# FFN down projection rewritten as a seven-product 2x2 block scheme, with new weight packing, weight preparation and chunked accumulation into the residual

A Trainium2 kernel in Tile, reviewed for correctness before it was run.

## The reference

~~~python
import math
import jax, jax.numpy as jnp
from jax import lax
import numpy as np
D_MODEL = 1024
BATCH = 1
SEQ = 512
DEPTH = 2
SSD_HEADS = 16
SSD_HEAD_DIM = 64
SSD_INNER = SSD_HEADS * SSD_HEAD_DIM
SSD_GROUPS = 2
SSD_STATE = 128
SSD_CONV = 4
SSD_CHUNK = 128
SSD_CONV_CH = SSD_INNER + 2 * SSD_GROUPS * SSD_STATE
SB_HEADS = 16
SB_HEAD_DIM = 64
SB_INNER = SB_HEADS * SB_HEAD_DIM
SB_BLOCK = 128
HY_SPLITS = [SSD_INNER, SSD_INNER + SSD_CONV_CH, SSD_INNER + SSD_CONV_CH + SSD_HEADS,
             SSD_INNER + SSD_CONV_CH + SSD_HEADS + SB_INNER,
             SSD_INNER + SSD_CONV_CH + SSD_HEADS + 2 * SB_INNER]
HY_IN_COLS = SSD_INNER + SSD_CONV_CH + SSD_HEADS + 3 * SB_INNER
HY_MIX = SSD_INNER + SB_INNER
ML_HEADS = 8
ML_QK_DIM = 64
ML_V_DIM = 128
ML_QK = ML_HEADS * ML_QK_DIM
ML_V = ML_HEADS * ML_V_DIM
ML_CHUNK = 128
ML_GATE_CAP = 15.0
ML_SPLITS = [ML_QK, 2 * ML_QK, 2 * ML_QK + ML_V, 2 * ML_QK + 2 * ML_V,
             2 * ML_QK + 2 * ML_V + ML_HEADS]
ML_IN_COLS = 2 * ML_QK + 2 * ML_V + 2 * ML_HEADS
D_FF = 2816
FFN_CONV = 3
RMS_EPS = 1e-6
N_EVEN = (DEPTH + 1) // 2
N_ODD = DEPTH // 2
kernel_name = "hybrid_ssd_stickbreak_mlstm_convffn"
def rmsnorm(x, w):
    xf = x.astype(jnp.float32)
    y = xf * lax.rsqrt(jnp.mean(xf * xf, axis=-1, keepdims=True) + RMS_EPS)
    return (y * w.astype(jnp.float32)).astype(x.dtype)
def causal_dwconv(x, w, b):
    k_width, ch = w.shape
    y = lax.conv_general_dilated(
        x, w[:, None, :].astype(x.dtype), window_strides=(1,),
        padding=[(k_width - 1, 0)], dimension_numbers=("NWC", "WIO", "NWC"),
        feature_group_count=ch)
    return y + b.astype(x.dtype)
def soft_cap(x, cap):
    return cap * jnp.tanh(x / cap)
def ssd_scan(xh, dt, a, bm, cm):
    bsz, seq, n_heads, p = xh.shape
    g, n = bm.shape[-2:]
    r = n_heads // g
    nc, l = seq // SSD_CHUNK, SSD_CHUNK
    x = (xh * dt[..., None]).reshape(bsz, nc, l, g, r, p)
    da = (dt * a).reshape(bsz, nc, l, g, r)
    bm = bm.reshape(bsz, nc, l, g, n)
    cm = cm.reshape(bsz, nc, l, g, n)
    a_cs = jnp.cumsum(da, axis=2)
    tri = jnp.tril(jnp.ones((l, l), dtype=bool))
    seg = a_cs[:, :, :, None] - a_cs[:, :, None, :]
    decay = jnp.exp(jnp.where(tri[:, :, None, None], seg, -jnp.inf))
    cb = jnp.einsum("bctgn,bcsgn->bctsg", cm, bm)
    y_diag = jnp.einsum("bctsg,bctsgr,bcsgrp->bctgrp", cb, decay, x)
    decay_end = jnp.exp(a_cs[:, :, -1:] - a_cs)
    chunk_states = jnp.einsum("bcsgn,bcsgr,bcsgrp->bcgrpn", bm, decay_end, x)
    chunk_decay = jnp.exp(a_cs[:, :, -1])
    def step(state, inp):
        dec, new = inp
        return dec[..., None, None] * state + new, state
    init = jnp.zeros((bsz, g, r, p, n), x.dtype)
    _, prev = lax.scan(step, init, (jnp.moveaxis(chunk_decay, 1, 0),
                                    jnp.moveaxis(chunk_states, 1, 0)))
    prev = jnp.moveaxis(prev, 0, 1)
    y_off = jnp.einsum("bctgn,bcgrpn,bctgr->bctgrp", cm, prev, jnp.exp(a_cs))
    return (y_diag + y_off).reshape(bsz, seq, n_heads, p)
def stick_breaking(q, k, v):
    bsz, n_heads, seq, dh = q.shape
    scale = dh ** -0.5
    outs = []
    for blk in range(seq // SB_BLOCK):
        t0 = blk * SB_BLOCK
        t1 = t0 + SB_BLOCK
        z = jnp.einsum("bhtd,bhsd->bhts", q[:, :, t0:t1], k[:, :, :t1]).astype(jnp.float32) * scale
        t_pos = t0 + jnp.arange(SB_BLOCK)
        s_pos = jnp.arange(t1)
        causal = s_pos[None, :] < t_pos[:, None]
        log_rem = jnp.where(causal, jax.nn.log_sigmoid(-z), 0.0)
        rem_after = lax.cumsum(log_rem, axis=3, reverse=True) - log_rem
        w = jnp.where(causal, jnp.exp(jax.nn.log_sigmoid(z) + rem_after), 0.0)
        outs.append(jnp.einsum("bhts,bhsd->bhtd", w.astype(v.dtype), v[:, :, :t1]))
    return jnp.concatenate(outs, axis=2)
def mlstm_chunkwise(q, k, v, logi, logf):
    bsz, seq, n_heads, kd = q.shape
    vd = v.shape[-1]
    nc, l = seq // ML_CHUNK, ML_CHUNK
    q = q.reshape(bsz, nc, l, n_heads, kd)
    k = k.reshape(bsz, nc, l, n_heads, kd)
    v = v.reshape(bsz, nc, l, n_heads, vd)
    logi = logi.reshape(bsz, nc, l, n_heads)
    logf = logf.reshape(bsz, nc, l, n_heads)
    b_cs = jnp.cumsum(logf, axis=2)
    g = b_cs[:, :, -1]
    w_end = g[:, :, None] - b_cs + logi
    m_loc = jnp.max(w_end, axis=2)
    e_end = jnp.exp(w_end - m_loc[:, :, None])
    loc_c = jnp.einsum("bcsh,bcshk,bcshv->bchkv", e_end, k, v)
    loc_n = jnp.einsum("bcsh,bcshk->bchk", e_end, k)
    def step(carry, inp):
        c_st, n_st, m_st = carry
        g_c, m_loc_c, lc, ln = inp
        m_new = jnp.maximum(g_c + m_st, m_loc_c)
        a_old = jnp.exp(g_c + m_st - m_new)
        a_loc = jnp.exp(m_loc_c - m_new)
        c_new = a_old[..., None, None] * c_st + a_loc[..., None, None] * lc
        n_new = a_old[..., None] * n_st + a_loc[..., None] * ln
        return (c_new, n_new, m_new), (c_st, n_st, m_st)
    init = (jnp.zeros((bsz, n_heads, kd, vd), q.dtype),
            jnp.zeros((bsz, n_heads, kd), q.dtype),
            jnp.zeros((bsz, n_heads), q.dtype))
    mv = lambda t: jnp.moveaxis(t, 1, 0)
    _, (c_prev, n_prev, m_prev) = lax.scan(step, init, (mv(g), mv(m_loc), mv(loc_c), mv(loc_n)))
    c_prev, n_prev, m_prev = mv(c_prev), mv(n_prev), mv(m_prev)
    bt = jnp.moveaxis(b_cs, 3, 2)
    it = jnp.moveaxis(logi, 3, 2)
    tri = jnp.tril(jnp.ones((l, l), dtype=bool))
    dmat = jnp.where(tri, bt[..., :, None] - bt[..., None, :] + it[..., None, :], -jnp.inf)
    inter = bt + m_prev[..., None]
    m_t = jnp.maximum(inter, jnp.max(dmat, axis=-1))
    sw = jnp.exp(dmat - m_t[..., None]) * jnp.einsum("bcthk,bcshk->bchts", q, k)
    inter_w = jnp.exp(inter - m_t)
    num = (jnp.einsum("bchts,bcshv->bcthv", sw, v)
           + jnp.einsum("bcthk,bchkv->bcthv", q, c_prev) * jnp.moveaxis(inter_w, 2, 3)[..., None])
    den = jnp.sum(sw, axis=-1) + jnp.einsum("bcthk,bchk->bcht", q, n_prev) * inter_w
    denom = jnp.maximum(jnp.abs(den), jnp.exp(-m_t))
    h = num / jnp.moveaxis(denom, 2, 3)[..., None]
    return h.reshape(bsz, seq, n_heads, vd)
def ssd_stickbreak_mixer(h, in_w, conv_w, conv_b, dt_bias, a_log, d_skip, ssd_norm_w,
                         q_norm_w, k_norm_w, out_w):
    bsz, seq, _ = h.shape
    f32 = jnp.float32
    z, xbc, dt_raw, q, k, v = jnp.split(h @ in_w, HY_SPLITS, axis=-1)
    xbc = jax.nn.silu(causal_dwconv(xbc, conv_w, conv_b))
    xs, bm, cm = jnp.split(xbc, [SSD_INNER, SSD_INNER + SSD_GROUPS * SSD_STATE], axis=-1)
    dt = jax.nn.softplus(dt_raw.astype(f32) + dt_bias.astype(f32))
    a = -jnp.exp(a_log.astype(f32))
    xh = xs.reshape(bsz, seq, SSD_HEADS, SSD_HEAD_DIM).astype(f32)
    y = ssd_scan(xh, dt, a,
                 bm.reshape(bsz, seq, SSD_GROUPS, SSD_STATE).astype(f32),
                 cm.reshape(bsz, seq, SSD_GROUPS, SSD_STATE).astype(f32))
    y = (y + xh * d_skip.astype(f32)[:, None]).reshape(bsz, seq, SSD_INNER).astype(h.dtype)
    y_ssd = rmsnorm(y * jax.nn.silu(z), ssd_norm_w)
    heads = lambda t: t.reshape(bsz, seq, SB_HEADS, SB_HEAD_DIM)
    qh = rmsnorm(heads(q), q_norm_w).transpose(0, 2, 1, 3)
    kh = rmsnorm(heads(k), k_norm_w).transpose(0, 2, 1, 3)
    vh = heads(v).transpose(0, 2, 1, 3)
    y_sb = stick_breaking(qh, kh, vh).transpose(0, 2, 1, 3).reshape(bsz, seq, SB_INNER)
    return jnp.concatenate([y_ssd, y_sb], axis=-1) @ out_w
def mlstm_mixer(h, in_w, i_b, f_b, norm_w, out_w):
    bsz, seq, _ = h.shape
    f32 = jnp.float32
    q, k, v, o, i_pre, f_pre = jnp.split(h @ in_w, ML_SPLITS, axis=-1)
    q = q.reshape(bsz, seq, ML_HEADS, ML_QK_DIM).astype(f32) * (ML_QK_DIM ** -0.5)
    k = k.reshape(bsz, seq, ML_HEADS, ML_QK_DIM).astype(f32)
    v = v.reshape(bsz, seq, ML_HEADS, ML_V_DIM).astype(f32)
    logi = soft_cap(i_pre.astype(f32) + i_b.astype(f32), ML_GATE_CAP)
    logf = jax.nn.log_sigmoid(soft_cap(f_pre.astype(f32) + f_b.astype(f32), ML_GATE_CAP))
    hm = mlstm_chunkwise(q, k, v, logi, logf)
    hm = rmsnorm(hm, norm_w.reshape(ML_HEADS, ML_V_DIM)).reshape(bsz, seq, ML_V).astype(h.dtype)
    return (hm * jax.nn.sigmoid(o)) @ out_w
def conv_ffn(h, up_w, conv_w, conv_b, down_w):
    u = causal_dwconv(h @ up_w, conv_w, conv_b)
    gate, val = jnp.split(u, 2, axis=-1)
    return (jax.nn.silu(gate) * val) @ down_w
def setup_inputs(seed: int = 0) -> dict:
    key = jax.random.key(seed)
    ks = jax.random.split(key, 24)
    f32 = jnp.float32
    nrm = lambda kk, shape, s: jax.random.normal(kk, shape, f32) * s
    dt0 = jnp.exp(jax.random.uniform(ks[5], (N_EVEN, SSD_HEADS), f32, math.log(1e-3), math.log(1e-1)))
    return {
        "x": nrm(ks[0], (BATCH, SEQ, D_MODEL), 1.0),
        "norm_w": 1.0 + nrm(ks[1], (DEPTH, 2, D_MODEL), 0.02),
        "hy_in_w": nrm(ks[2], (N_EVEN, D_MODEL, HY_IN_COLS), D_MODEL ** -0.5),
        "ssd_conv_w": nrm(ks[3], (N_EVEN, SSD_CONV, SSD_CONV_CH), SSD_CONV ** -0.5),
        "ssd_conv_b": nrm(ks[4], (N_EVEN, SSD_CONV_CH), 0.02),
        "ssd_dt_bias": dt0 + jnp.log(-jnp.expm1(-dt0)),
        "ssd_a_log": jnp.log(jax.random.uniform(ks[6], (N_EVEN, SSD_HEADS), f32, 1.0, 16.0)),
        "ssd_d": 1.0 + nrm(ks[7], (N_EVEN, SSD_HEADS), 0.02),
        "ssd_norm_w": 1.0 + nrm(ks[8], (N_EVEN, SSD_INNER), 0.02),
        "sb_q_norm_w": 1.0 + nrm(ks[9], (N_EVEN, SB_HEAD_DIM), 0.02),
        "sb_k_norm_w": 1.0 + nrm(ks[10], (N_EVEN, SB_HEAD_DIM), 0.02),
        "hy_out_w": nrm(ks[11], (N_EVEN, HY_MIX, D_MODEL), HY_MIX ** -0.5),
        "ml_in_w": nrm(ks[12], (N_ODD, D_MODEL, ML_IN_COLS), D_MODEL ** -0.5),
        "ml_i_b": nrm(ks[13], (N_ODD, ML_HEADS), 0.01),
        "ml_f_b": jnp.linspace(3.0, 6.0, ML_HEADS, dtype=f32) + nrm(ks[14], (N_ODD, ML_HEADS), 0.02),
        "ml_norm_w": 1.0 + nrm(ks[15], (N_ODD, ML_V), 0.02),
        "ml_out_w": nrm(ks[16], (N_ODD, ML_V, D_MODEL), ML_V ** -0.5),
        "ffn_up_w": nrm(ks[17], (DEPTH, D_MODEL, 2 * D_FF), D_MODEL ** -0.5),
        "ffn_conv_w": nrm(ks[18], (DEPTH, FFN_CONV, 2 * D_FF), FFN_CONV ** -0.5),
        "ffn_conv_b": nrm(ks[19], (DEPTH, 2 * D_FF), 0.02),
        "ffn_down_w": nrm(ks[20], (DEPTH, D_FF, D_MODEL), D_FF ** -0.5),
    }
def reference(x, norm_w, hy_in_w, ssd_conv_w, ssd_conv_b, ssd_dt_bias, ssd_a_log, ssd_d,
              ssd_norm_w, sb_q_norm_w, sb_k_norm_w, hy_out_w, ml_in_w, ml_i_b, ml_f_b,
              ml_norm_w, ml_out_w, ffn_up_w, ffn_conv_w, ffn_conv_b, ffn_down_w):
    h = x
    for layer in range(DEPTH):
        j = layer // 2
        hn = rmsnorm(h, norm_w[layer, 0])
        if layer % 2 == 0:
            h = h + ssd_stickbreak_mixer(hn, hy_in_w[j], ssd_conv_w[j], ssd_conv_b[j],
                                         ssd_dt_bias[j], ssd_a_log[j], ssd_d[j], ssd_norm_w[j],
                                         sb_q_norm_w[j], sb_k_norm_w[j], hy_out_w[j])
        else:
            h = h + mlstm_mixer(hn, ml_in_w[j], ml_i_b[j], ml_f_b[j], ml_norm_w[j], ml_out_w[j])
        h = h + conv_ffn(rmsnorm(h, norm_w[layer, 1]), ffn_up_w[layer], ffn_conv_w[layer],
                         ffn_conv_b[layer], ffn_down_w[layer])
    return h
_drawn_inputs = setup_inputs
def setup_inputs(seed=0):
    import zlib
    import numpy as np
    out = dict(_drawn_inputs(seed))
    spreads = {}
    factors = {'ssd_conv_b': 2.804,
     'ssd_d': 6.142,
     'ssd_norm_w': 4.189,
     'sb_q_norm_w': 8.0,
     'sb_k_norm_w': 8.0,
     'ml_i_b': 8.0,
     'ml_norm_w': 7.594,
     'ffn_conv_b': 3.175}
    for name, (base, spread) in spreads.items():
        noise = np.random.default_rng([zlib.crc32(name.encode()), seed]).standard_normal(out[name].shape)
        drawn = base * np.exp(spread * noise) if base else spread * noise
        out[name] = __import__('jax').numpy.asarray(drawn.astype(out[name].dtype))
    for name, factor in factors.items():
        out[name] = (out[name] * factor).astype(out[name].dtype)
    return out
~~~

## The kernel before

This version passed the check below.

Parts that the change does not touch are left out, as marked.

~~~python
import heapq
import math
import re
import numpy as np
import concourse.bass as bass
import concourse.tile as tile
from concourse import mybir
F32 = mybir.dt.float32
F32R = mybir.dt.float32r
AF = mybir.ActivationFunctionType
ALU = mybir.AluOpType
AX = mybir.AxisListType
PSUM = bass.MemoryType.PSUM
P = 128
T = 512
NB = 4
KD = 8
EPS = 1e-6
FF = 22
def _feat(w):
    k, n = w.shape
    return list(w.reshape(k // P, P, n // P, P).transpose(2, 1, 0, 3))
def _tok(w):
    return list(w.reshape(4, 2, P, -1).transpose(0, 2, 1, 3))
def _units(i):
    hy, ml = i["hy_in_w"][0], i["ml_in_w"][0]
    u = []
    qw, kw, vw = hy[:, 2576:3600], hy[:, 3600:4624], hy[:, 4624:5648]
    xbc, z = _feat(hy[:, 1024:2560]), _feat(hy[:, 0:1024])
    wo = i["hy_out_w"][0]
    oa, ob = _feat(wo[:1024]), _feat(wo[1024:])
    for kind, n in [x for _, xs in L0_PLAN for x in xs]:
        if kind == "xbc":
            u.append(xbc[n])
        elif kind == "kqv":
            c = slice(P * n, P * n + P)
            dt = hy[:, 2560:2576] if n == 0 else hy[:, 0:0]
            m = np.concatenate([kw[:, c], qw[:, c], vw[:, c], dt], axis=1)
            u += _tok(m) if n else list(m.reshape(KD, P, -1))
        elif kind == "z":
            u.append(z[n])
        elif kind == "a":
            u.append(oa[n])
    u += ob
    u += _ffn_units(i, 0)
    q, k, v, o = _feat(ml[:, 0:512]), _feat(ml[:, 512:1024]), ml[:, 1024:2048], _feat(ml[:, 2048:3072])
    for kind, n in L1_ORDER:
        if kind == "q":
            u.append(q[n])
        elif kind == "k":
            u.append(k[n])
        elif kind == "v":
            if n:
                u += _tok(v[:, 512:1024])
            else:
                for c in range(2):
                    u += _tok(np.concatenate([v[:, 256 * c : 256 * c + 256], ml[:, 3072 + 8 * c : 3080 + 8 * c]], axis=1))
        elif kind == "o":
            u.append(o[n])
    u += _feat(i["ml_out_w"][0])
    u += _ffn_units(i, 1)
    return u
def _ffn_units(i, l):
    u = []
    up = _feat(i["ffn_up_w"][l])
    for j in range(FF):
        u += [up[j], up[FF + j]]
    dn = i["ffn_down_w"][l]
    parts = [_feat(dn[a:b]) for a, b in DOWN]
    for c in range(8):
        u += [p[c] for p in parts]
    return u
DOWN = [(0, 1024), (1024, 2048), (2048, 2816)]
X = lambda kind, *ns: [(kind, n) for n in ns]
L0_PLAN = [
    (None, X("kqv", 0) + X("xbc", 1, 2, 0, 8, 10, 3)),
    (("ssd", 0), X("xbc", 9, 4)),
    (("ssd", 1), X("kqv", 1) + X("xbc", 5, 7) + X("z", 0) + X("xbc", 11)),
    (("ssd", 2), X("xbc", 6) + X("z", 3)),
    (("ssd", 3), X("kqv", 2) + X("z", 2, 1)),
    (("att", 0), X("kqv", 3)),
    (("att", 1), X("kqv", 4) + X("z", 4)),
    (("att", 2), X("kqv", 5)),
    (("att", 3), X("s", 2) + X("kqv", 6) + X("z", 7) + X("s", 0, 1) + X("z", 5, 6) + X("s", 3, 4, 5, 6, 7)),
    (("att", 4), X("a", 0) + X("kqv", 7)),
    (("att", 6), X("a", 1, 2)),
    (("att", 5), X("a", 3, 4)),
    (("att", 7), X("a", 5, 6, 7) + X("b", 0, 1)),
]
STEPS = {"ssd": 10, "att": 6, "kqv": 6}
L1_ORDER = X("v", 0) + X("k", 0) + X("q", 0) + X("k", 1) + X("q", 1) + X("k", 2) + X("q", 2) + X("k", 3) + X("q", 3) + X("v", 1)
for _n in range(4):
    L1_ORDER += X("o", _n) + X("y", _n)
L1_ORDER += X("o", 4, 5, 6, 7)
L1_CUTS = 5, 10, 14
OUT_SPLIT = 3
B_PAIRS = 6
WARM = 9
# ... lines 99 to 105 left out
C_ID, C_TRI, C_SCAN, C_ONE, C_N = 0, 128, 256, 768, 896
def _params(i):
    cols, off = [], {}
    def add(name, a):
        off[name] = sum(c.shape[1] for c in cols)
        cols.append(a)
    col = lambda v: np.asarray(v).reshape(-1, P).T
    for l in range(2):
        for n in range(2):
# ... lines 115 to 120 left out
    add("wq", col(np.tile(i["sb_q_norm_w"][0], 2)))
    add("wk", col(np.tile(i["sb_k_norm_w"][0], 2)))
# ... lines 123 to 127 left out
    rows = np.concatenate([i["ssd_dt_bias"][0], i["ssd_a_log"][0], i["ml_i_b"][0], i["ml_f_b"][0]])
    add("rows", np.broadcast_to(rows[None, :], (P, rows.size)))
    return np.ascontiguousarray(np.concatenate(cols, axis=1)), off
class View:
    def __init__(self, base, shape, chain=()):
        self.base, self.shape, self.chain = base, tuple(shape), chain
    def _then(self, shape, method, *args, **kw):
        return View(self.base, shape, self.chain + ((method, args, kw),))
    def __getitem__(self, idx):
        idx = idx if isinstance(idx, tuple) else (idx,)
# ... lines 138 to 143 left out
        return self._then(shape, "__getitem__", idx if len(idx) > 1 else idx[0])
    def rearrange(self, pattern, **sizes):
        side = lambda t: [x.strip("()").split() for x in re.findall(r"\([^)]*\)|\S+", t)]
        left, right = (side(t) for t in pattern.split("->"))
# ... lines 148 to 165 left out
class VTile:
    def __init__(self, pool, shape, dt, tag, name, bufs):
        self.pool, self.shape, self.dt, self.tag, self.name, self.bufs = pool, shape, dt, tag, name, bufs
        self.psum = pool.space == PSUM
        self.made = None
    def real(self):
        if self.made is None:
            kw = {"tag": self.tag, "bufs": self.bufs} if self.tag else {}
            self.made = self.pool.real.tile(list(self.shape), self.dt, name=self.name, **kw)
        return self.made
class Pool:
    def __init__(self, real, bufs, space=None):
        self.real, self.bufs, self.space = real, bufs, space
    def tile(self, shape, dt, tag=None, name=None, bufs=None):
        t = VTile(self, tuple(shape), dt, tag, name, bufs or self.bufs)
        return View(t, shape)
class Call:
    __slots__ = ("engine", "method", "args", "kw", "outs", "ins", "cost", "func", "i", "preds", "succs", "left", "ready")
class Engine:
    def __init__(self, rec, name):
        self.rec, self.name = rec, name
    def __getattr__(self, method):
        return lambda *args, **kw: self.rec.add(self.name, method, args, kw)
LATENCY = {("scalar", "vector"): 131, ("vector", "scalar"): 128, ("vector", "vector"): 127, ("scalar", "scalar"): 140,
           ("scalar", "tensor"): 270, ("vector", "tensor"): 202, ("tensor", "scalar"): 197, ("tensor", "vector"): 197}
SLACK = 200
SAME_TABLE = 60
TABLES = {AF.Exp: 1, AF.Tanh: 1, AF.Sigmoid: 2, AF.Silu: 3}
class Recorder:
    def __init__(self):
        self.calls = []
        for e in ("tensor", "vector", "scalar", "gpsimd", "sync"):
            setattr(self, e, Engine(self, e))
    def add(self, engine, method, args, kw):
        c = Call()
        c.engine, c.method, c.args, c.kw, c.i = engine, method, args, kw, len(self.calls)
        views = [a for a in args if isinstance(a, View)] + [a for a in kw.values() if isinstance(a, View)]
        c.outs, c.ins = views[:1], views[1:]
        c.func = next((a for a in args if a in TABLES), None) if method == "activation" else None
        c.cost = self.cost(c)
        self.calls.append(c)
    @staticmethod
    def cost(c):
        out = c.outs[0]
        n = math.prod(out.shape[1:])
        psum = any(isinstance(v.base, VTile) and v.base.psum for v in c.ins)
        if c.engine == "tensor":
            m = c.ins[0].shape[-1]
            if c.method == "transpose":
                return max(109, 2.5 + n / 1.2)
            if c.ins[0].base.dt == F32R:
                return max(n / 2.4 + 2.5, m * 0.84)
            return max(4 * n / 2.4 + 5, 3.4 * m)
        if c.engine == "vector":
            rate = 0.52 if c.method == "tensor_scalar" and not psum else 1.042
            if c.method == "reciprocal":
                rate = 6.2
            if c.method == "tensor_reduce":
                n = math.prod(c.ins[0].shape[1:])
            return 69 + rate * n + (60 if c.method == "scalar_tensor_tensor" and n > 200 else 0)
        if c.engine == "scalar":
            ptr = sum(isinstance(c.kw.get(k), View) for k in ("bias", "scale"))
            return (52 if psum else 94) + 0.833 * n + 93.5 * ptr
        if c.engine == "sync":
            return math.prod(out.shape) * 4 / 360.0
        return 60 + 2.0 * n
    def order(self):
        calls = self.calls
        writer, readers, uses, first = {}, {}, {}, {}
        for c in calls:
            preds = {}
            for v in c.ins + c.outs:
                t = v.base
                if not isinstance(t, VTile):
                    continue
                first.setdefault(t, c)
                uses.setdefault(t, set()).add(c.i)
                if t in writer:
                    preds[writer[t]] = True
            ins = [v.base for v in c.ins if isinstance(v.base, VTile)]
            outs = [v.base for v in c.outs if isinstance(v.base, VTile)]
            for t in outs:
                for r in readers.get(t, ()):
                    preds.setdefault(r, False)
            for t in ins:
                readers.setdefault(t, []).append(c.i)
# ... lines 252 to 254 left out
            c.preds, c.succs, c.ready = preds, [], 0.0
            c.left = len(preds)
            for p in preds:
                calls[p].succs.append(c.i)
        turn, count, freed, waiting, needs = {}, {}, {}, {}, {}
        for t, c in sorted(first.items(), key=lambda x: x[1].i):
            key = (t.pool, t.tag)
            if t.tag:
                turn[t] = count.get(key, 0)
                count[key] = turn[t] + 1
                needs.setdefault(c.i, []).append(t)
        remaining = {t: len(u) for t, u in uses.items()}
        engines = ("tensor", "vector", "scalar", "gpsimd", "sync")
        free = dict.fromkeys(engines, 0.0)
        soon = {e: [] for e in engines}
        now = {e: [] for e in engines}
        table, done, result = None, {}, []
        def offer(c):
            for t in needs.get(c.i, ()):
                key = (t.pool, t.tag)
                f = freed.setdefault(key, [])
                k = turn[t] - t.bufs
                if k >= len(f):
                    waiting.setdefault((key, k), []).append(c)
                    return
                if k >= 0:
                    c.ready = max(c.ready, f[k] + 100)
            heapq.heappush(soon[c.engine], (c.ready, c.i))
        for c in calls:
            if c.left == 0:
                offer(c)
        while len(result) < len(calls):
            best = None
            for e in engines:
                while soon[e] and soon[e][0][0] <= free[e]:
                    heapq.heappush(now[e], heapq.heappop(soon[e])[1])
                if now[e]:
                    start = free[e]
                elif soon[e]:
                    start = soon[e][0][0]
                else:
                    continue
                if best is None or start < best[0]:
                    best = (start, e)
            assert best is not None, "no call can be issued"
            start, e = best
            if now[e]:
                i = now[e][0]
                if e == "scalar" and TABLES.get(calls[i].func, table) != table:
                    same = [j for j in now[e] if TABLES.get(calls[j].func, table) == table and j < i + SAME_TABLE]
                    i = min(same, default=i)
                now[e].remove(i)
                heapq.heapify(now[e])
            else:
                i = heapq.heappop(soon[e])[1]
            c = calls[i]
            cost = c.cost
            if e == "scalar" and TABLES.get(c.func, table) != table:
                table = TABLES[c.func]
                cost += 1283
            end = start + cost
            free[e] = end if e != "sync" else start + max(cost, 100)
            if e == "sync":
                end = start + 2000 + cost
            done[i] = end
            result.append((start, i))
            for j in c.succs:
                d = calls[j]
                raw = d.preds[i]
                lag = LATENCY.get((e, d.engine), 150) + SLACK if e != d.engine else LATENCY.get((e, e), 150) if raw else 0
                if e == d.engine == "tensor":
                    lag = 0
                d.ready = max(d.ready, end + lag)
                d.left -= 1
                if d.left == 0:
                    offer(d)
            for t in {v.base for v in c.ins + c.outs if isinstance(v.base, VTile) and v.base.tag}:
                remaining[t] -= 1
                if remaining[t] == 0:
                    key = (t.pool, t.tag)
                    f = freed.setdefault(key, [])
                    f.append(end)
                    for d in waiting.pop((key, len(f) - 1), ()):
                        offer(d)
        self.length, self.starts = max(done.values()), result
        return [i for _, i in result]
    def issue(self, nc):
        for i in self.order():
            c = self.calls[i]
            r = lambda a: a.real() if isinstance(a, View) else a
            getattr(getattr(nc, c.engine), c.method)(*(r(a) for a in c.args), **{k: r(v) for k, v in c.kw.items()})
W_BUFS = 5
RAW_BUFS = 2
SLOTS = 71
SLOT = 520
class Net:
    def __init__(self, tc, pools, xT, w, sizes, pp, off, cc, out):
        self.nc = Recorder()
        self.const, self.wp, self.slots, self.small, self.psp, self.dram = pools
        self.xT, self.out = View(xT, xT.shape), View(out, out.shape)
        self.off = off
        self.w, self.sizes = View(w, w.shape), sizes
        self.wpos, self.wi = 0, 0
        self.wq = []
        self.n = 0
        nc = self.nc
        c = self.const.tile([P, C_N], F32, name="cc")
        self.cc, self.cc_src = c, View(cc, cc.shape)
        self.pp = self.const.tile([P, pp.shape[1]], F32, name="pp")
        self.pp_src = View(pp, pp.shape)
        self.ones_r = self.const.tile([P, 2], F32R, name="ones_r")
        self.ident, self.tri, self.ones = c[:, 0:P], c[:, P : 2 * P], c[:, C_ONE : C_ONE + P]
        self.scan_mask = c[:, C_SCAN : C_SCAN + T]
    def name(self, s):
        self.n += 1
        return f"{s}_{self.n}"
    def slot(self, s="s", dt=F32, n=T):
        return self.slots.tile([P, SLOT], dt, tag="slot", name=self.name(s))[:, 0:n]
    def sm(self, s="m", n=64, dt=F32, tag="sm", bufs=None):
        t = self.small.tile([P, 64], dt, tag=tag, name=self.name(s))
        return t[:, 0:n]
    def ps(self, tag="pj"):
        pool = "proj" if tag == "pj" else "work"
        return self.psp.tile([P, T], F32, tag=pool, name=self.name(tag))
    def param(self, name, n=0, w=1):
        o = self.off[name] + n
        return self.pp[:, o : o + w]
    def load_unit(self, tile):
        n = self.sizes[self.wi]
        src = self.w[self.wpos : self.wpos + P * n].rearrange("(p n) -> p n", p=P)
        self.wpos += P * n
        self.wi += 1
        self.nc.sync.dma_start(tile[:, 0:n], src)
        return tile[:, 0:n]
    def prefetch(self, held=0):
        nc = self.nc
        while self.wi < len(self.sizes) and len(self.wq) + held < W_BUFS:
            raw = self.load_unit(self.wp.tile([P, 1024], F32, tag="raw", bufs=RAW_BUFS, name=self.name("raw")))
            n = raw.shape[-1]
            hi = self.wp.tile([P, 1024], F32R, tag="hi", bufs=W_BUFS, name=self.name("hi"))[:, 0:n]
            lo = self.wp.tile([P, 1024], F32R, tag="lo", bufs=W_BUFS, name=self.name("lo"))[:, 0:n]
            nc.scalar.copy(hi, raw)
            nc.vector.tensor_tensor(lo, raw, hi.bitcast(F32), op=ALU.subtract)
            self.wq.append((hi, lo))
    def unit(self, held=0):
        self.prefetch(held)
        u = self.wq.pop(0)
        self.prefetch(held + 1)
        return u
    def mm3(self, ps, a, b, start, stop):
        mm = self.nc.tensor.matmul
        mm(ps, a[0], b[0], start=start, stop=False)
        mm(ps, a[0], b[1], start=False, stop=False)
        mm(ps, a[1], b[0], start=False, stop=stop)
    def split(self, src, s="x", n=T):
        hi, lo = self.slot(s + "h", F32R, n), self.slot(s + "l", F32R, n)
        self.nc.scalar.copy(hi, src)
        self.nc.vector.tensor_tensor(lo, src, hi.bitcast(F32), op=ALU.subtract)
        return hi, lo
    def split_scaled(self, src, scale, s="x", n=T):
        hi, lo = self.slot(s + "h", F32R, n), self.slot(s + "l", F32R, n)
        self.nc.scalar.activation(hi, src, AF.Copy, scale=scale)
        self.nc.vector.scalar_tensor_tensor(lo, src, scale, hi.bitcast(F32), op0=ALU.mult, op1=ALU.subtract)
        return hi, lo
    def transpose(self, out, in_):
        k = in_.shape[0]
        self.nc.tensor.transpose(out, in_, self.ident[0:k, 0:k])
    def feat(self, ps, xs, u=None, start=True, stop=True, tiles=None):
        hi, lo = u or self.unit()
        k = hi.shape[-1] // P
        for j in tiles or range(k):
            c = slice(j * P, (j + 1) * P)
            self.mm3(ps, (hi[:, c], lo[:, c]), xs[j], start and j == 0, stop and j == k - 1)
    def tok_units(self):
        ws = []
        for j in range(4):
            hi, lo = self.unit(held=j)
            n = hi.shape[-1] // 2
            ws += [(hi[:, c], lo[:, c]) for c in (slice(0, n), slice(n, 2 * n))]
        return ws
    def tok_block(self, ps, xs, ws, tb):
        t = slice(tb * P, (tb + 1) * P)
        n = ws[0][0].shape[-1]
        for k in range(KD):
            self.mm3(ps[:, 0:n], (xs[k][0][:, t], xs[k][1][:, t]), ws[k], k == 0, k == KD - 1)
    def rsqrt(self, y, x, n):
        v, I32 = self.nc.vector, mybir.dt.int32
# ... lines 442 to 445 left out
        for _ in range(3):
            v.tensor_tensor(b, y, y, op=ALU.mult)
            v.tensor_tensor(b, b, m, op=ALU.mult)
            v.scalar_tensor_tensor(y, b, 1.5, y, op0=ALU.add, op1=ALU.mult)
    def sumsq_add(self, acc, src, first):
        if first:
            self.nc.scalar.activation(acc, src, AF.Square)
            return
        sq = self.slot("sq")
        self.nc.scalar.activation(sq, src, AF.Square)
        self.nc.vector.tensor_tensor(acc, acc, sq, op=ALU.add)
    def rstd(self, acc, nfeat):
        nc = self.nc
        ps = self.ps("tt")
        parts = self.split(acc, "acc")
        for tb in range(NB):
            for j, p in enumerate(parts):
                nc.tensor.matmul(ps[:, 2 * tb : 2 * tb + 2], p[:, tb * P : (tb + 1) * P], self.ones_r, start=j == 0, stop=j == 1)
        var, r = self.sm("var", 4, tag="keep"), self.sm("rstd", 4, tag="keep")
        nc.vector.tensor_scalar(var, ps[:, 0 : 2 * NB : 2], 1.0 / nfeat, EPS, op0=ALU.mult, op1=ALU.add)
        nc.gpsimd.tensor_tensor(r, var, self.mhalf[:, 0:NB], op=ALU.pow)
        rep, pb, rb = self.slot("rep"), self.ps("tt"), self.slot("rb")
        nc.vector.tensor_copy(self.v3(rep, NB), r.unsqueeze(2).broadcast_to([P, NB, P]))
        for tb in range(NB):
            self.transpose(pb[:, tb * P : (tb + 1) * P], rep[:, tb * P : (tb + 1) * P])
        nc.scalar.copy(rb, pb)
        return var, r, rb
    def norm(self, h, wname, xs=None):
# ... lines 474 to 496 left out
    def ssd_gates(self, x):
# ... lines 498 to 525 left out
        self.acs = self.dram.tile([16, T], F32, name="acsd")
# ... lines 527 to 554 left out
    def ssd_quad(self, q, xs, cs, bt, cb):
# ... lines 556 to 594 left out
        for k in range(2):
# ... lines 596 to 618 left out
            yield
    def z_tile(self, xs, rb, n, y, acc, first):
        nc = self.nc
        ps = self.ps()
# ... lines 623 to 629 left out
    def kqv(self, xs, ev, r, pr, dt=None, ws=None):
# ... lines 631 to 633 left out
        V = [self.slot("V", F32R), self.slot("V", F32R)]
# ... lines 635 to 667 left out
        KL, K, Q = [], [], []
# ... lines 669 to 682 left out
    def sb_pair(self, pr):
        nc = self.nc
        K, KL, Q, V = self.kqv_of[pr]
        yt, yl = self.slot("ysb"), self.slot("ysl")
        self.ysb[pr] = yt
        for e in range(2):
# ... lines 689 to 691 left out
            for seg in ((0, 1), (2,), (3,)):
# ... lines 693 to 717 left out
                for keys in ((0, 1),) if t0 == 0 else ((0, 1), (2, 3)):
# ... lines 719 to 726 left out
                    wh, wl = self.split(pt[:, 0:n], "wT", n)
                    def product(j, lo):
                        k, tb0, a, b = spans[j]
                        v = V[k // 2][:, (k % 2) * 256 + e * P : (k % 2) * 256 + (e + 1) * P]
# ... lines 731 to 741 left out
    def ml_gates(self, x):
# ... lines 743 to 775 left out
        self.mrow = self.dram.tile([8, T], F32, name="mrow")
# ... lines 777 to 795 left out
    def ml_k(self, xs, rb, n):
# ... lines 797 to 800 left out
        KL, K = [], []
# ... lines 802 to 811 left out
    def ml_q(self, xs, rb, n):
# ... lines 813 to 817 left out
        for e in range(2):
# ... lines 819 to 822 left out
            self.mq[n].append(qs)
    def ml_v(self, xs, r, half, gates=None):
        nc = self.nc
        self.mv[half] = [[None, None] for _ in range(NB)]
# ... lines 827 to 847 left out
    def ml_core(self, half):
        nc, v = self.nc, self.nc.vector
        V = self.mv[half]
        hc = lambda ap, c, n=4: ap[:, c * 8 + half * 4 : c * 8 + half * 4 + n]
        sws = []
        for hh in range(4):
# ... lines 854 to 856 left out
            E = self.slot("E")
# ... lines 858 to 882 left out
        for c in range(NB):
# ... lines 884 to 902 left out
            if c < 3:
                new = self.slot("C", n=260)
                for j in range(2):
                    pst = self.ps("yy")
                    kc = slice(j * P, (j + 1) * P)
                    self.mm3(self.v3(pst[:, 0:260], 2), (kws[c][0][:, kc], kws[c][1][:, kc]), (V[c][j][:, :, 0], V[c][j][:, :, 1]), True, True)
                    for par in range(2):
                        rows = slice(par * 64, par * 64 + 64)
                        o = new[rows, j * 130 : j * 130 + 130]
                        if c == 0:
                            nc.scalar.copy(o, pst[rows, par * 130 : par * 130 + 130])
                        else:
                            hh = 2 * j + par
# ... lines 916 to 918 left out
                for par in range(2):
                    own, other = slice(par * 64, par * 64 + 64), slice(64 - par * 64, P - par * 64)
                    t, tl = self.slot("Ch", F32R, 260), self.slot("Cl", F32R, 260)
                    nc.scalar.copy(t[own], C[own])
                    nc.scalar.copy(t[other], C[own])
                    for to in (own, other):
                        v.tensor_tensor(tl[to], C[own], t[own].bitcast(F32), op=ALU.subtract)
                    Ch.append(t)
                    Cl.append(tl)
            r, ss, f = self.sm("r", 4), self.sm("ss", 4), self.sm("f", 4)
            v.scalar_tensor_tensor(r, n3[:, :, 128], -1.0, n3[:, :, 128], op0=ALU.mult, op1=ALU.max)
            v.tensor_tensor(r, r, hc(self.emt, c), op=ALU.max)
            v.reciprocal(r, r)
            sq = self.slot("sq")
            nc.scalar.activation(self.v3(sq, 4), n3[:, :, 0:128], AF.Square)
            v.tensor_reduce(ss, self.v3(sq, 4), axis=AX.X, op=ALU.add)
            v.tensor_tensor(ss, ss, r, op=ALU.mult)
            v.tensor_tensor(ss, ss, r, op=ALU.mult)
            v.tensor_scalar(ss, ss, 1.0 / 128, EPS, op0=ALU.mult, op1=ALU.add)
            nc.gpsimd.tensor_tensor(f, ss, self.mhalf[:, 0:4], op=ALU.pow)
            v.tensor_tensor(f, f, r, op=ALU.mult)
            hm = self.slot("hm")
            v.tensor_tensor(self.v3(hm, 4), n3[:, :, 0:128], f.unsqueeze(2).broadcast_to([P, 4, P]), op=ALU.mult)
            outs.append(hm)
            yield
        self.hm[half] = outs
    def ml_o(self, xs, rb, n):
        nc = self.nc
        ps = self.ps()
        self.feat(ps, xs)
        o = self.slot("o")
        nc.vector.tensor_tensor(o, ps, rb, op=ALU.mult)
        nc.scalar.activation(o, o, AF.Sigmoid)
        self.so[n] = o
    def ml_y(self, h):
        nc = self.nc
        half, hh = h // 4, h % 4
        pt = self.ps("tt")
        for c in range(NB):
            self.transpose(pt[:, c * P : (c + 1) * P], self.hm[half][c][:, hh * P : (hh + 1) * P])
        y = self.so[h]
        nc.vector.scalar_tensor_tensor(y, pt, self.param("mn", h), y, op0=ALU.mult, op1=ALU.mult)
        return self.split(y, "my")
    def ffn(self, l, h, last):
        nc = self.nc
        xs, _, _, rb = self.norm(h, f"nw{l}1")
        ss = []
        for j in range(FF):
            cc = []
            for part in range(2):
                n = j + part * FF
                ps = self.ps(("pj", "zz", "yy")[self.n % 3])
                self.feat(ps, xs)
                u, c = self.slot("u"), self.slot("c")
                nc.vector.tensor_tensor(u, ps, rb, op=ALU.mult)
                nc.scalar.activation(c, u, AF.Identity, scale=self.param(f"fw{l}2", n), bias=self.param(f"fb{l}", n))
                for d in (1, 2):
                    nc.vector.scalar_tensor_tensor(c[:, d:T], u[:, 0 : T - d], self.param(f"fw{l}{2 - d}", n), c[:, d:T],
                                                   op0=ALU.mult, op1=ALU.add)
                cc.append(c)
            nc.scalar.activation(cc[0], cc[0], AF.Silu)
            nc.vector.tensor_tensor(cc[1], cc[0], cc[1], op=ALU.mult)
            ss.append(self.split(cc[1], "s"))
        for c in range(8):
            ps = self.ps(("pj", "zz", "yy", "tt")[c % 4])
            k0 = 0
            for a, b in DOWN:
                k1 = k0 + (b - a) // P
                self.feat(ps, ss[k0:k1], start=k0 == 0, stop=k1 == FF)
                k0 = k1
            nc.vector.tensor_tensor(h[c], ps, h[c], op=ALU.add)
            if last:
                nc.sync.dma_start(self.out[c], h[c])
    def load_x(self, a=0, b=KD):
        h = []
        for k in range(a, b):
            t = self.slot("h")
            self.nc.sync.dma_start(t, self.xT[k])
            h.append(t)
        return h
    def run(self):
        nc = self.nc
        self.mhalf = self.const.tile([P, 8], F32, name="mhalf")
        nc.vector.memset(self.mhalf, -0.5)
        warm = self.slot("warm", F32R)
        nc.gpsimd.memset(warm.bitcast(F32), 0.0)
        ps = self.ps()
        for k in range(WARM):
            nc.tensor.matmul(ps, warm[:, 0:P], warm, start=True, stop=True)
        nc.sync.dma_start(self.pp, self.pp_src)
        h, raw = [], []
        for k in range(KD):
            h += self.load_x(k, k + 1)
            raw.append(self.load_unit(self.slot("w0")))
        nc.sync.dma_start(self.cc, self.cc_src)
        xs, w0 = [], []
        for k in range(KD):
            xs.append(self.split_scaled(h[k], self.param("nw00", k), "xn"))
            w0.append(self.split(raw[k], "w0", raw[k].shape[-1]))
        del raw
        nc.scalar.copy(self.ones_r, self.ones[:, 0:2])
        self.wqk = self.const.tile([P, 1], F32, name="wqk")
        nc.vector.scalar_tensor_tensor(self.wqk, self.param("wq"), 0.125, self.param("wk"), op0=ALU.mult, op1=ALU.mult)
        xs, var, r, rb = self.norm(h, "nw00", xs)
        del h
# ... lines 1024 to 1026 left out
        xt, S = {}, {}
        def item(kind, n):
            if kind == "xbc":
                xt[n] = self.xbc_tile(xs, rb, n)
                if n >= 10:
                    S["bc", n - 10] = self.ssd_bc(xt.pop(n - 2), xt.pop(n))
                yield
            elif kind == "kqv":
                dt = self.sm("dtx") if n == 0 else None
                for k, _ in enumerate(self.kqv(xs, ev, r, n, dt, w0 if n == 0 else None)):
                    if n == 0 and k == NB - 1:
                        self.ssd_gates(dt)
                    yield
            elif kind == "ssd":
                yield from self.ssd_quad(n, (xt[2 * n], xt[2 * n + 1]), *S["bc", n // 2])
            elif kind == "att":
                yield from self.sb_pair(n)
            elif kind == "z":
                if "acc" not in S:
                    S["acc"] = self.slot("zacc")
                    S["first"] = n
                self.z_tile(xs, rb, n, xt[n], S["acc"], n == S["first"])
                yield
            elif kind == "s":
                S[n] = self.split_scaled(xt.pop(n), self.param("sn", n), "ys")
                yield
# ... lines 1053 to 1091 left out
        def mproj(a, b):
            for kind, n in L1_ORDER[a:b]:
# ... lines 1094 to 1096 left out
                elif kind == "q":
                    self.ml_q(xs, rb, n)
                    yield
                elif kind == "v":
                    gates = None if n else self.sm("gates", 64)
                    yield from self.ml_v(xs, r, n, gates)
                    if n == 0:
                        self.ml_gates(gates)
                elif kind == "o":
                    self.ml_o(xs, rb, n)
                    yield
                else:
                    ys[n] = self.ml_y(n)
                    yield
        ys = {}
        a, b, c = L1_CUTS
        cost = lambda a, b: sum(4 if x[0] == "v" else 1 for x in L1_ORDER[a:b])
        drain(mproj(0, a))
        weave(self.ml_core(0), 9, mproj(a, b), cost(a, b))
        weave(self.ml_core(1), 9, mproj(b, c), cost(b, c))
        drain(mproj(c, len(L1_ORDER)))
        begun = []
        for k in range(8):
            if k not in ys:
                ys[k] = self.ml_y(k)
            if k == 3:
                for c in range(OUT_SPLIT):
                    begun.append((self.ps(), self.unit(held=c)))
                    self.feat(begun[c][0], ys, begun[c][1], tiles=range(4))
        for c in range(8):
            if c < OUT_SPLIT:
                ps, u = begun[c]
                self.feat(ps, ys, u, tiles=range(4, 8))
            else:
                ps = self.ps(("pj", "zz", "yy", "tt")[c % 4])
                self.feat(ps, ys)
            nc.vector.tensor_tensor(h[c], ps, h[c], op=ALU.add)
        self.ffn(1, h, True)
def drain(g):
    for _ in g:
        pass
def weave(a, na, b, nb):
    ia = ib = 0
    while a is not None or b is not None:
        if a is not None and (b is None or ia * nb <= ib * na):
            ia += 1
            if next(a, "end") == "end":
                a = None
        else:
            ib += 1
            if next(b, "end") == "end":
                b = None
def build(tc, xT, w, sizes, pp, off, cc, out):
    with tc.tile_pool(name="const", bufs=1) as const, tc.tile_pool(name="wp", bufs=1) as wp, \
            tc.tile_pool(name="slots", bufs=SLOTS) as slots, tc.tile_pool(name="small", bufs=12) as small, \
            tc.tile_pool(name="psp", bufs=4, space=PSUM) as psp, tc.tile_pool(name="dram", bufs=1, space=bass.MemoryType.DRAM) as dram:
        pools = Pool(const, 1), Pool(wp, 1), Pool(slots, SLOTS), Pool(small, 12), Pool(psp, 4, PSUM), Pool(dram, 1)
        net = Net(tc, pools, xT, w, sizes, pp, off, cc, out)
        net.run()
        with tc.manual_schedule():
            net.nc.issue(tc.nc)
        return net.nc
def prepare(inputs):
    i = {k: np.asarray(v) for k, v in inputs.items()}
    units = _units(i)
    sizes = [u.size // P for u in units]
    w = np.concatenate([u.reshape(-1) for u in units])
    pp, off = _params(i)
    xT = np.ascontiguousarray(i["x"][0].T).reshape(KD, P, T)
    return {"xT": xT, "w": w, "pp": pp, "cc": _consts()}, sizes, off
def kernel(**inputs):
    import concourse.bacc as bacc
    from concourse.bass_utils import run_bass_kernel_spmd
    arrays, sizes, off = prepare(inputs)
    nc = bacc.Bacc("TRN2", target_bir_lowering=False, num_devices=1)
    aps = {k: nc.dram_tensor(f"in_{k}", a.shape, F32, kind="ExternalInput").ap() for k, a in arrays.items()}
    out = nc.dram_tensor("out_h", (KD, P, T), F32, kind="ExternalOutput").ap()
    with tile.TileContext(nc) as tc:
        build(tc, aps["xT"], aps["w"], sizes, aps["pp"], off, aps["cc"], out)
    res = run_bass_kernel_spmd(nc, [{f"in_{k}": a for k, a in arrays.items()}], core_ids=[0])
    got = np.asarray(res.results[0]["out_h"])
    return np.ascontiguousarray(got.reshape(KD * P, T).T)[None]
~~~

## The change

The down projection of both FFN layers is the target. Its first 20 input tiles are grouped in pairs, and the token axis is split in half, so each 2x2 by 2x2 block product takes seven multiplications instead of eight (Winograd's form). Weight sums are formed on chip as the weights stream in. Part of the low-half computation moves to GpSimd accumulating DMAs, which relieves VectorE. Each chunk's result is added to the residual as soon as its activations exist, and the last two input tiles keep the ordinary path.

~~~diff
--- before.py
+++ after.py
@@ -62,16 +62,24 @@
     return u
 def _ffn_units(i, l):
     u = []
     up = _feat(i["ffn_up_w"][l])
-    for j in range(FF):
-        u += [up[j], up[FF + j]]
     dn = i["ffn_down_w"][l]
-    parts = [_feat(dn[a:b]) for a, b in DOWN]
-    for c in range(8):
-        u += [p[c] for p in parts]
+    for kind, n in FFN_PLAN:
+        if kind == "up":
+            u += [up[n], up[FF + n]]
+        elif kind == "down":
+            a, b = CHUNKS[n]
+            t = dn[a * P : b * P].reshape((b - a) // 2, 2, P, 4, 2, P).transpose(3, 2, 4, 1, 0, 5)
+            u += [x.reshape(P, 4, (b - a) // 2, P) for x in t]
+        else:
+            t = dn[REST * P :].reshape(FF - REST, P, 8, P).transpose(1, 2, 0, 3)
+            u += [t[:, 4 * k : 4 * k + 4].reshape(P, -1, P) for k in range(2)]
     return u
-DOWN = [(0, 1024), (1024, 2048), (2048, 2816)]
+CHUNKS = [(0, 8), (8, 16), (16, 20)]
+REST = 20
+FFN_PLAN = [("up", j) for j in range(9)] + [("down", 0)] + [("up", j) for j in range(9, 17)] + [("down", 1)]
+FFN_PLAN += [("up", j) for j in range(17, FF)] + [("down", 2), ("rest", 0)]
 X = lambda kind, *ns: [(kind, n) for n in ns]
 L0_PLAN = [
     (None, X("kqv", 0) + X("xbc", 1, 2, 0, 8, 10, 3)),
     (("ssd", 0), X("xbc", 9, 4)),
@@ -225,8 +233,10 @@
             return 69 + rate * n + (60 if c.method == "scalar_tensor_tensor" and n > 200 else 0)
         if c.engine == "scalar":
             ptr = sum(isinstance(c.kw.get(k), View) for k in ("bias", "scale"))
             return (52 if psum else 94) + 0.833 * n + 93.5 * ptr
+        if c.engine == "gpsimd" and c.method == "dma_start":
+            return 1000
         if c.engine == "sync":
             return math.prod(out.shape) * 4 / 360.0
         return 60 + 2.0 * n
     def order(self):
@@ -315,8 +325,10 @@
             end = start + cost
             free[e] = end if e != "sync" else start + max(cost, 100)
             if e == "sync":
                 end = start + 2000 + cost
+            elif c.method == "dma_start":
+                end = start + 6000
             done[i] = end
             result.append((start, i))
             for j in c.succs:
                 d = calls[j]
@@ -354,9 +366,9 @@
         self.xT, self.out = View(xT, xT.shape), View(out, out.shape)
         self.off = off
         self.w, self.sizes = View(w, w.shape), sizes
         self.wpos, self.wi = 0, 0
-        self.wq = []
+        self.wq, self.wtiles = [], self.weight_tiles()
         self.n = 0
         nc = self.nc
         c = self.const.tile([P, C_N], F32, name="cc")
         self.cc, self.cc_src = c, View(cc, cc.shape)
@@ -378,35 +390,80 @@
         return self.psp.tile([P, T], F32, tag=pool, name=self.name(tag))
     def param(self, name, n=0, w=1):
         o = self.off[name] + n
         return self.pp[:, o : o + w]
-    def load_unit(self, tile):
-        n = self.sizes[self.wi]
+    def next_unit(self):
+        n = self.sizes[self.wi][0]
         src = self.w[self.wpos : self.wpos + P * n].rearrange("(p n) -> p n", p=P)
         self.wpos += P * n
         self.wi += 1
-        self.nc.sync.dma_start(tile[:, 0:n], src)
-        return tile[:, 0:n]
+        return src
+    def load_unit(self, tile):
+        src = self.next_unit()
+        tile = tile[:, 0 : src.shape[-1]]
+        self.nc.sync.dma_start(tile, src)
+        return tile
+    def raw_tile(self):
+        return self.wp.tile([P, 1024], F32, tag="raw", bufs=RAW_BUFS, name=self.name("raw"))
+    def split_weights(self, parts, srcs={}):
+        hi, lo = (self.wp.tile([P, 1024], F32R, tag=t, bufs=W_BUFS, name=self.name(t)) for t in ("hi", "lo"))
+        a = 0
+        for p in parts:
+            s = slice(a, a + p.shape[-1])
+            self.nc.scalar.copy(hi[:, s], p)
+            if p in srcs:
+                self.nc.scalar.activation(lo[:, s], hi[:, s].bitcast(F32), AF.Copy, scale=-1.0)
+                self.nc.gpsimd.dma_start(lo[:, s], srcs[p], accum_op=ALU.add)
+            else:
+                self.nc.vector.tensor_tensor(lo[:, s], p, hi[:, s].bitcast(F32), op=ALU.subtract)
+            a = s.stop
+        return hi[:, 0:a], lo[:, 0:a]
+    def weight_tiles(self):
+        v = self.nc.vector
+        while self.wi < len(self.sizes):
+            n, blocks = self.sizes[self.wi]
+            if not blocks:
+                yield self.split_weights([self.load_unit(self.raw_tile())])
+                continue
+            src, kb, raws = self.next_unit(), n // 4, []
+            for a in range(0, n, 1024):
+                raws.append(self.raw_tile())
+                self.nc.sync.dma_start(raws[-1], src[:, a : a + 1024])
+            per = 1024 // kb
+            w = lambda i, m=1: raws[i // per][:, i % per * kb : (i % per + m) * kb]
+            w12, w22 = w(0, 2), w(3)
+            srcs = {w12: src[:, 0 : 2 * kb], w22: src[:, 3 * kb : n]}
+            tile = lambda s: self.slot(s, n=kb)
+            p1, p2 = tile("P1"), tile("P2")
+            if per == 2:
+                yield self.split_weights([w12], srcs)
+            v.tensor_tensor(p1, w(2), w(3), op=ALU.add)
+            v.tensor_tensor(p2, p1, w(0), op=ALU.add)
+            yield self.split_weights([p2, p1] if per == 2 else [w12, p2, p1], srcs)
+            p3, p4 = tile("P3"), tile("P4")
+            v.tensor_tensor(p3, w(0), w(2), op=ALU.add)
+            v.tensor_tensor(p4, p2, w(1), op=ALU.add)
+            if per == 2:
+                yield self.split_weights([p3, p4])
+                yield self.split_weights([w22], srcs)
+            else:
+                yield self.split_weights([p3, p4, w22], srcs)
     def prefetch(self, held=0):
-        nc = self.nc
-        while self.wi < len(self.sizes) and len(self.wq) + held < W_BUFS:
-            raw = self.load_unit(self.wp.tile([P, 1024], F32, tag="raw", bufs=RAW_BUFS, name=self.name("raw")))
-            n = raw.shape[-1]
-            hi = self.wp.tile([P, 1024], F32R, tag="hi", bufs=W_BUFS, name=self.name("hi"))[:, 0:n]
-            lo = self.wp.tile([P, 1024], F32R, tag="lo", bufs=W_BUFS, name=self.name("lo"))[:, 0:n]
-            nc.scalar.copy(hi, raw)
-            nc.vector.tensor_tensor(lo, raw, hi.bitcast(F32), op=ALU.subtract)
-            self.wq.append((hi, lo))
+        while len(self.wq) + held < W_BUFS:
+            u = next(self.wtiles, None)
+            if u is None:
+                return
+            self.wq.append(u)
     def unit(self, held=0):
         self.prefetch(held)
         u = self.wq.pop(0)
         self.prefetch(held + 1)
         return u
-    def mm3(self, ps, a, b, start, stop):
+    def mm3(self, ps, a, b, start, stop, **kw):
         mm = self.nc.tensor.matmul
-        mm(ps, a[0], b[0], start=start, stop=False)
-        mm(ps, a[0], b[1], start=False, stop=False)
-        mm(ps, a[1], b[0], start=False, stop=stop)
+        mm(ps, a[0], b[0], start=start, stop=False, **kw)
+        mm(ps, a[0], b[1], start=False, stop=False, **kw)
+        mm(ps, a[1], b[0], start=False, stop=stop, **kw)
     def split(self, src, s="x", n=T):
         hi, lo = self.slot(s + "h", F32R, n), self.slot(s + "l", F32R, n)
         self.nc.scalar.copy(hi, src)
         self.nc.vector.tensor_tensor(lo, src, hi.bitcast(F32), op=ALU.subtract)
@@ -961,10 +1018,18 @@
         return self.split(y, "my")
     def ffn(self, l, h, last):
         nc = self.nc
         xs, _, _, rb = self.norm(h, f"nw{l}1")
-        ss = []
-        for j in range(FF):
+        pairs, ss, first = {}, [], None
+        for kind, j in FFN_PLAN:
+            if kind == "down":
+                a, b = CHUNKS[j]
+                for c in range(4):
+                    self.down_blocks([pairs[k] for k in range(a // 2, b // 2)], h, c)
+                continue
+            if kind == "rest":
+                self.down_rest(ss, h, last)
+                continue
             cc = []
             for part in range(2):
                 n = j + part * FF
                 ps = self.ps(("pj", "zz", "yy")[self.n % 3])
@@ -977,16 +1042,70 @@
                                                    op0=ALU.mult, op1=ALU.add)
                 cc.append(c)
             nc.scalar.activation(cc[0], cc[0], AF.Silu)
             nc.vector.tensor_tensor(cc[1], cc[0], cc[1], op=ALU.mult)
-            ss.append(self.split(cc[1], "s"))
+            if j >= REST:
+                ss.append(self.split(cc[1], "s"))
+            elif j % 2:
+                pairs[j // 2] = self.token_sums(first, cc[1])
+            else:
+                first = cc[1]
+    def token_sums(self, c1, c2):
+        v = self.nc.vector
+        a, b = slice(0, T // 2), slice(T // 2, T)
+        t = self.slot("B11", F32R)
+        self.nc.scalar.copy(t[:, a], c1[:, a])
+        v.tensor_tensor(t[:, b], c1[:, a], t[:, a].bitcast(F32), op=ALU.subtract)
+        s2 = self.split(c2, "s")
+        f, g = self.slot("F"), self.slot("G")
+        v.tensor_tensor(f[:, a], c1[:, a], c1[:, b], op=ALU.subtract)
+        v.scalar_tensor_tensor(f[:, b], c2[:, b], -1.0, f[:, a], op0=ALU.mult, op1=ALU.subtract)
+        fs = self.split(f, "F")
+        v.tensor_tensor(g[:, a], c2[:, b], c1[:, b], op=ALU.subtract)
+        v.scalar_tensor_tensor(g[:, b], f[:, b], -1.0, c2[:, a], op0=ALU.mult, op1=ALU.subtract)
+        gs = self.split(g, "G")
+        half = lambda t, s: (t[0][:, s], t[1][:, s])
+        return {"11": (t[:, a], t[:, b]), "21": half(s2, a), "22": half(s2, b),
+                "n1": half(fs, a), "n2": half(fs, b), "t3": half(gs, a), "t4": half(gs, b)}
+    def down_blocks(self, xs, h, c):
+        v = self.nc.vector
+        kb, n = len(xs) * P, T // 2
+        a, b = slice(0, n), slice(n, T)
+        X, Z, Y = (self.ps(t)[:, 0:n] for t in (("pj", "yy", "zz"), ("yy", "pj", "pj"))[c % 2])
+        h1, h2 = h[2 * c], h[2 * c + 1]
+        at = {"i": 0, "u": None}
+        def product(ps, form, more=False):
+            i, per = at["i"], 1024 // kb
+            if i % per == 0:
+                at["u"] = self.unit()
+            hi, lo = at["u"]
+            at["i"] = i + 1
+            for k, x in enumerate(xs):
+                s = slice(i % per * kb + k * P, i % per * kb + k * P + P)
+                self.mm3(ps, (hi[:, s], lo[:, s]), x[form], not more and k == 0, k == len(xs) - 1, skip_group_check=more)
+        add = lambda o, ps, op=ALU.add: v.tensor_tensor(o, o, ps, op=op)
+        product(X, "11")
+        product(Z, "21")
+        add(h1[:, a], X)
+        product(X, "n2", True)
+        add(h1[:, a], Z)
+        product(Y, "n1")
+        add(h1[:, b], X)
+        product(X, "t3", True)
+        add(h2[:, b], Y, ALU.subtract)
+        product(Y, "22", True)
+        add(h2[:, b], X, ALU.subtract)
+        product(X, "t4", True)
+        add(h1[:, b], Y)
+        add(h2[:, a], X, ALU.subtract)
+    def down_rest(self, ss, h, last):
+        nc, n = self.nc, len(ss) * P
         for c in range(8):
+            if c % 4 == 0:
+                hi, lo = self.unit()
+            s = slice(c % 4 * n, c % 4 * n + n)
             ps = self.ps(("pj", "zz", "yy", "tt")[c % 4])
-            k0 = 0
-            for a, b in DOWN:
-                k1 = k0 + (b - a) // P
-                self.feat(ps, ss[k0:k1], start=k0 == 0, stop=k1 == FF)
-                k0 = k1
+            self.feat(ps, ss, (hi[:, s], lo[:, s]))
             nc.vector.tensor_tensor(h[c], ps, h[c], op=ALU.add)
             if last:
                 nc.sync.dma_start(self.out[c], h[c])
     def load_x(self, a=0, b=KD):
@@ -1158,9 +1277,9 @@
         return net.nc
 def prepare(inputs):
     i = {k: np.asarray(v) for k, v in inputs.items()}
     units = _units(i)
-    sizes = [u.size // P for u in units]
+    sizes = [(u.size // P, u.ndim == 4) for u in units]
     w = np.concatenate([u.reshape(-1) for u in units])
     pp, off = _params(i)
     xT = np.ascontiguousarray(i["x"][0].T).reshape(KD, P, T)
     return {"xT": xT, "w": w, "pp": pp, "cc": _consts()}, sizes, off
~~~

## The check

The check is the build for the chip, then a run in the instruction-level simulator with its race detector on. The run must end, and the outputs must be finite and agree with the reference within bounds. The ways it can end:

A. it passes
B. a data race: two accesses to the same memory (SBUF, PSUM or DRAM) that nothing orders, a PSUM bank conflict among them
C. a semaphore race: a wait that different increments can meet, or an increment or clear that is not ordered with a wait and can change what the wait sees
D. deadlock or hang: instructions wait on each other for ever, whether the build finds the cycle, the simulator stops, or the run times out
E. NaN or inf turns up in an output or on the way
F. wrong values: finite, but they differ from the reference by more than the check allows
G. a read of memory that was never written or still holds another tile's data, or an access out of bounds
H. the build refuses the kernel: no space, an operand or instruction that the hardware rules do not allow, or a check of the builder such as low-precision accumulation
I. the chip stops the program with an error

## The review, before the run

**Algebra.** With blocks w0..w3 (index 2·out+in) the code forms p1=w2+w3, p2=p1+w0, p3=w0+w2, p4=p2+w1. `token_sums` gives n1=B11−B12, n2=−(B22−B12+B11), t3=B22−B12, t4=−n2−B21.
- X is w0·B11, then +p2·n2, +p3·t3, +w3·t4. Y is p1·n1, then +p4·B22. Z is w1·B21.
- Expanding the four quarter updates gives C11=w0B11+w1B21, C12=U2+Y, C22=−(U3+P5) and C21=−X. All four equal the plain products, signs included.

**Layout.** The transpose `(3, 2, 4, 1, 0, 5)` gives out, in, k, column per partition, which matches `w(i)`, `h[2 * c]`, `h[2 * c + 1]` and the k-slices in `product`.
- kb=512: the tiles are [w0 w1], [p2 p1], [p3 p4], [w3], fetched at i=0,2,4,6.
- kb=256: the tiles are [w0 w1 p2 p1], [p3 p4 w3], fetched at i=0,4.
- `FFN_PLAN` drives both the packing and the consumption. Chunks need pairs 0–3, 4–7 and 8–9, and these are ready after up 8, 16 and 21.
- Only down units have `ndim == 4`. The rest units are (P, 8, P) and are read c-major, as packed. No column beyond those written is read.

**Weight buffers.** A 2048-wide unit takes both raw buffers. Every read of them is recorded before the generator asks for the next unit, so at most 2 are live.
- hi/lo: the popped tile plus four queued makes 5, equal to `W_BUFS`. `product` finishes one tile before it calls `self.unit()` again.
- The recorded order therefore fits the slots, so the earliest unissued call can always go. No cycle was found.

**Slots.** The base is 8 h + 16 xs + rb = 25. Four pairs at 7 slots add 28, and one waiting `first` brings it to 54. Temporaries and P1–P4 take the peak to about 60 of 71. The old version reached about 70.

**PSUM.** Each of X, Y and Z owns a whole bank, and the two tags have four buffers each.
- The first group starts with `start=True` and later groups use `start=False`. The Trainium skill's PSUM page says such matmuls accumulate where the bit is set. VectorE reads do not alter the bits, and nothing else starts a group in that bank.
- Each read, such as `add(h1[:, a], X)`, comes after a `stop`. The next accumulation into X is ordered behind that read as write-after-read. `skip_group_check=more` covers the reopened groups.

**Residual.** h is changed before later `up` tiles run, but `xs` and `rb` were taken from h by `self.norm` beforehand. Output DMAs follow the last add in `down_rest`.

**Bookkeeping.** `p in srcs` compares views by identity, and the same objects are passed. The generator starts only after `load_unit` has consumed the eight w0 units.

**Least trusted place.** `self.nc.gpsimd.dma_start(lo[:, s], srcs[p], accum_op=ALU.add)` combines an accumulate with an fp32-to-float32r destination.
- The Trainium skill's DMA page (DMA: Bandwidth & Descriptors) puts both accumulate and cast on GpSimd only, and the issuing engine here is GpSimd. It does not say outright that the two combine.
- ACT writes −hi first. The DMA overwrites those bytes, so it must follow ACT, and the matmuls must follow the DMA. The recorder also chains writes to one tile. The DRAM source is never written, and no two accumulating DMAs write into one `lo` tile.
- If the add is done in fp32, lo=raw−hi as before. If the source were rounded before the add, lo would become zero and precision would drop.
- A producer rule for float32r operands looks unlikely to bite. The accumulating DMA, like the other writers of `hi` and `lo`, writes through a float32r view.
- Each transfer has 128 rows of 1 to 4 KiB, a modest descriptor count.

**Numerics.** Three matmul passes per product are kept, sums are fp32, and the extra cancellation costs a small factor.

Chances: A 0.70, B 0.03, C 0.02, D 0.04, E 0.01, F 0.07, G 0.02, H 0.10, I 0.01.

Forecast: A.

## The result

The version passed the check. It also gave the right result on a Trainium2 chip.

## Which parts matter

Each of these was run through the same check:

- the change without its part at lines 229 to 319 (from `if c.engine == "sync":`) of the kernel before: passed the check

## Why

The check passed, and the version gave the right result on a Trainium2 chip. The one run with a part left out also passed. It removed the two cost lines for GpSimd DMAs, the `return 1000` and `end = start + 6000`. In the code those numbers feed `order`, which sets the order in which calls are issued. An order computed with other DMA times also passed, which fits the code: the accesses are ordered by tile dependencies, not by estimated times.

**Accumulating DMA.** ScalarE writes −hi with `self.nc.scalar.activation(lo[:, s], hi[:, s].bitcast(F32), AF.Copy, scale=-1.0)`. hi is already rounded, so the negation loses nothing. The DMA then adds the raw weight from DRAM.
- `add` takes the DMA's `lo` as its output. `order` makes every call that touches a tile a successor of that tile's writer, so ACT, DMA and matmul are chained. Tile supplies the semaphores.
- The Trainium skill's page "DMA: Bandwidth & Descriptors" says that nothing holds the destination bytes between an accumulate's read and its write. Another write that lands in between is lost, so an access left unordered can lose data.
- The page also gives accumulate and cast to GpSimd, which is the engine used. Issuing the same call from `nc.sync` would break both rules (not run).

**PSUM groups that reopen.** X collects four products, and its running value is read after the first, second, third and fourth. Three things keep this right.
- `self.ps` allocates `[P, T]` fp32, a whole 2 KiB bank, although only 256 columns are used. Had X and Y shared one bank, Y's first matmul would have cleared X's written bits, and X's next product would have overwritten its sum (the Trainium skill's page "PSUM — Partial Sum Buffer"; not run).
- `not more and k == 0` starts each of X, Y and Z once per `down_blocks` call.
- Each read is recorded before the next product into that bank. Moving `add(h1[:, b], X)` below `product(X, "t3", True)` would put the third product into the wrong quarter (not run).

**Algebra.** Y = p1·n1 + p4·B22 and X after two products sum to w0·B12 + w1·B22. The final X equals −w2·B11 − w3·B21, and the code subtracts it. The other two quarters also reduce to the plain block products.

**Weight order.** `product` counts seven blocks: w0, w1, p2, p1, p3, p4, w3.
- With kb = 512 the yielded tiles are `[w12]`, `[p2, p1]`, `[p3, p4]`, `[w22]`, fetched at i = 0, 2, 4, 6.
- With kb = 256 they are `[w12, p2, p1]` and `[p3, p4, w22]`, fetched at i = 0 and 4.
- Writing `[p1, p2]` would have swapped two equal-sized blocks, giving finite wrong values (not run).

**Buffers.** A 2048-column unit takes both raw buffers. When the queue is full, `weight_tiles` pauses at a `yield` and has not yet asked for another raw tile. All reads of the two buffers are thus recorded before the next load. One tile in use plus four queued equals `W_BUFS = 5`. In `ffn` the slot tag holds 25 long-lived tiles, 28 for four pairs and one `first`, which makes 54 of 71 before temporaries.

**Not settled.** The runs do not show at what precision the DMA adds into float32r. If the source were first rounded the same way as hi, lo would be zero, and whether the bounds would notice is not run. The error margin and the speed are not shown either.

## On a chip

This version also gave the right result on a Trainium2 chip, so for the inputs run there the accumulating DMA and the reopened PSUM groups worked on silicon. A simulator pass alone would leave open the DMA's read-modify-write timing and its rounding into float32r. The first rests on the ordering of the ACT write, the DMA and the matmuls described above, and nothing shown settles the second. Speed on the chip is not shown.

## The review in hindsight

The review forecast A, and A is the result. Three steps decided it. It reduced the four quarter updates to plain block products. It found that X, Y and Z own a whole bank each, with every read ordered before the next accumulation. It matched the yielded weight tiles to the i values at which `product` fetches them.

It also named the right place to distrust, `self.nc.gpsimd.dma_start(lo[:, s], srcs[p], accum_op=ALU.add)`, and closed its ordering correctly: "it must follow ACT, and the matmuls must follow the DMA".

Two gaps are real. "the extra cancellation costs a small factor" carries no number, although p4 adds four weight blocks and t4 combines four activation blocks. The changed cost lines for GpSimd DMAs were not discussed either. One sentence would have closed them: they feed `order`, while the accesses themselves are ordered by tile dependencies. The run without them is consistent with this.

## What to carry to other kernels

When a PSUM bank is read and then accumulated into again, check five things: one starting matmul for that bank, no other group in its 2 KiB, each read after a `stop`, each read ordered after the product it needs and before the next one, and `skip_group_check` on the reopened groups. For an accumulating DMA, find what orders it after the writer of its destination and before every reader and every later writer, because the hardware does not hold those bytes. When products with precomputed sums replace plain ones, expand each output by hand and count packed blocks against fetched blocks. Cost estimates in a scheduler should change only the issue order; the run without the DMA cost lines passed here.
